# A change to a kernel

A Trainium2 kernel in Tile. Each change is traced through the code before it is run; then its result is given, and at the end why.

## The inputs

From the reference program:

~~~python
D_MODEL = 1024
BATCH = 1
SEQ = 2048
DEPTH = 1
EPS = 1e-6
CONV_WIDTH = 4
MIX_WIDTH = 2 * D_MODEL
ATT_HEAD_DIM = 64
ATT_WIDTH = MIX_WIDTH // 4
ATT_HEADS = ATT_WIDTH // ATT_HEAD_DIM
Q_BLOCK = 128
SSD_HEAD_DIM = 64
SSD_WIDTH = MIX_WIDTH // 2
SSD_HEADS = SSD_WIDTH // SSD_HEAD_DIM
SSD_GROUPS = 2
SSD_STATE = 128
SSD_CHUNK = 128
SSD_CONV_DIM = SSD_WIDTH + 2 * SSD_GROUPS * SSD_STATE
DT_MIN = 0.001
DT_MAX = 0.1
LRU_WIDTH = MIX_WIDTH // 4
LRU_BLOCKS = 8
LRU_BLOCK_DIM = LRU_WIDTH // LRU_BLOCKS
LRU_C = 8.0
IN_SIZES = (ATT_WIDTH, ATT_WIDTH, ATT_WIDTH, ATT_WIDTH, ATT_HEADS,
            SSD_WIDTH, SSD_CONV_DIM, SSD_HEADS,
            LRU_WIDTH, LRU_WIDTH)
D_IN = sum(IN_SIZES)
kernel_name = 'hymba_fox_ssd_rglru_hybrid'
_drawn_inputs = setup_inputs
def setup_inputs(seed: int = 0) -> dict:
    key = jax.random.key(seed)
    ks = jax.random.split(key, 24)
    f32 = jnp.float32
    L = DEPTH
    nrm = lambda k, s: jax.random.normal(k, s, f32)
    x = nrm(ks[0], (BATCH, SEQ, D_MODEL))
    norm_g = 1.0 + 0.05 * nrm(ks[1], (L, D_MODEL))
    w_in = nrm(ks[2], (L, D_MODEL, D_IN)) * D_MODEL ** -0.5
    q_norm_g = 1.0 + 0.05 * nrm(ks[3], (L, ATT_HEAD_DIM))
    k_norm_g = 1.0 + 0.05 * nrm(ks[4], (L, ATT_HEAD_DIM))
    forget_b = jax.random.uniform(ks[5], (L, ATT_HEADS), f32, minval=1.0, maxval=4.0)
    ssd_conv_w = nrm(ks[6], (L, CONV_WIDTH, SSD_CONV_DIM)) * CONV_WIDTH ** -0.5
    ssd_conv_b = 0.02 * nrm(ks[7], (L, SSD_CONV_DIM))
    dt0 = jnp.exp(jax.random.uniform(ks[8], (L, SSD_HEADS), f32) * (math.log(DT_MAX) - math.log(DT_MIN)) + math.log(DT_MIN))
    ssd_dt_bias = dt0 + jnp.log(-jnp.expm1(-dt0))
    ssd_a_log = jnp.log(jax.random.uniform(ks[9], (L, SSD_HEADS), f32, minval=1.0, maxval=16.0))
    ssd_d = 1.0 + 0.1 * nrm(ks[10], (L, SSD_HEADS))
    ssd_norm_g = 1.0 + 0.05 * nrm(ks[11], (L, SSD_WIDTH))
    lru_conv_w = nrm(ks[12], (L, CONV_WIDTH, LRU_WIDTH)) * CONV_WIDTH ** -0.5
    lru_conv_b = 0.02 * nrm(ks[13], (L, LRU_WIDTH))
    lru_w_a = nrm(ks[14], (L, LRU_BLOCKS, LRU_BLOCK_DIM, LRU_BLOCK_DIM)) * LRU_BLOCK_DIM ** -0.5
    lru_b_a = 0.02 * nrm(ks[15], (L, LRU_WIDTH))
    lru_w_x = nrm(ks[16], (L, LRU_BLOCKS, LRU_BLOCK_DIM, LRU_BLOCK_DIM)) * LRU_BLOCK_DIM ** -0.5
    lru_b_x = 0.02 * nrm(ks[17], (L, LRU_WIDTH))
    a_pow_c = jax.random.uniform(ks[18], (L, LRU_WIDTH), f32, minval=0.9, maxval=0.999)
    s = a_pow_c ** (1.0 / LRU_C)
    lru_lambda = jnp.log(s) - jnp.log1p(-s)
    w_out = nrm(ks[19], (L, MIX_WIDTH, D_MODEL)) * MIX_WIDTH ** -0.5
    return {'x': x, 'norm_g': norm_g, 'w_in': w_in, 'q_norm_g': q_norm_g, 'k_norm_g': k_norm_g,
            'forget_b': forget_b, 'ssd_conv_w': ssd_conv_w, 'ssd_conv_b': ssd_conv_b,
            'ssd_dt_bias': ssd_dt_bias, 'ssd_a_log': ssd_a_log, 'ssd_d': ssd_d,
            'ssd_norm_g': ssd_norm_g, 'lru_conv_w': lru_conv_w, 'lru_conv_b': lru_conv_b,
            'lru_w_a': lru_w_a, 'lru_b_a': lru_b_a, 'lru_w_x': lru_w_x, 'lru_b_x': lru_b_x,
            'lru_lambda': lru_lambda, 'w_out': w_out}
def setup_inputs(seed=0):
    import zlib
    import numpy as np
    out = dict(_drawn_inputs(seed))
    spreads = {}
    factors = {'q_norm_g': 8.0, 'k_norm_g': 8.0, 'ssd_conv_b': 3.497, 'lru_b_a': 64.0, 'lru_b_x': 52.417}
    for name, (base, spread) in spreads.items():
        noise = np.random.default_rng([zlib.crc32(name.encode()), seed]).standard_normal(out[name].shape)
        drawn = base * np.exp(spread * noise) if base else spread * noise
        out[name] = jnp.asarray(drawn.astype(out[name].dtype))
    for name, factor in factors.items():
        out[name] = (out[name] * factor).astype(out[name].dtype)
    return out
~~~

## The kernel

This version passes the check below. Parts that the changes do not touch are left out, as marked.

~~~python
from contextlib import ExitStack
import concourse.bass as bass
import concourse.tile as tile
from concourse import mybir
from concourse.masks import make_identity
from concourse._compat import with_exitstack
F32 = mybir.dt.float32
F32R = mybir.dt.float32r
I32 = mybir.dt.int32
BF16 = mybir.dt.bfloat16
AF = mybir.ActivationFunctionType
ALU = mybir.AluOpType
AX = mybir.AxisListType
PSUM = bass.MemoryType.PSUM
DRAM = bass.MemoryType.DRAM
P = 128
S = 2048
D = 1024
NT = S // P
KD = D // P
EPS = 1e-6
C_Q, C_K, C_V, C_ZA, C_F, C_ZS, C_X, C_DT, C_XL, C_ZL = (
    0, 512, 1024, 1536, 2048, 2056, 3080, 4616, 4632, 5144)
NEG = -1.0e30
NSL = 8
NQ = 4
QB = 5
FIRST = 12
RATE = 290
LEAD = 3
ZPOOL = True
LORD = "x0 x1 z0 g0 x2 z1 g1 x3 z2 z3 g2 g3"
LAG = 4
HP = 700
AHEAD = 1
AVL = 3
LT = 3
END = 14
MORE = 2
NDV = 3
UP, DOWN = (0, 1, 2, 3, 4, 5, 6, 7), (7, 6, 5, 4, 3, 2, 1, 0)
ORD = (DOWN,) + (UP,) * 6 + (DOWN,)
XB = 7
PB = (2, 3, 2, 1)
@with_exitstack
def hybrid_block(ctx, tc, x, norm_g, w_in, q_norm_g, k_norm_g, forget_b, ssd_conv_w, ssd_conv_b,
# ... lines 47 to 49 left out
    def tpool(**kw):
        if kw.get("space") is not DRAM:
            kw["reuse_waits"] = "tile"
        return tc.tile_pool(**kw)
    V, A, G, T = nc.vector, nc.scalar, nc.gpsimd, nc.tensor
    dma = nc.sync.dma_start
# ... lines 56 to 61 left out
    def dram(name, shape, dt=F32):
        return dp.tile(shape, dt, name=name, tag=name)
# ... lines 64 to 76 left out
    gt_d = [dram(f"gt_d{g}", [4, P, S]) for g in range(2)]
    at_d = dram("at_d", [4, P, S])
    lr_d = [dram(f"lr_d{m}", [P, S]) for m in range(4)]
    def ctile(name, shape, dt=F32):
        return cp.tile(shape, dt, name=name, tag=name)
    ident = ctile("ident", [P, P])
# ... lines 83 to 85 left out
    tri = ctile("tri", [P, P])
    G.affine_select(out=tri, in_=ones, pattern=[[1, P]], compare_op=ALU.is_ge, fill=0.0,
                    base=0, channel_multiplier=-1)
    drow = ctile("drow", [P, 16])
    G.dma_start(drow, ssd_d[0:1, :].partition_broadcast(P))
    NV = 102
# ... lines 92 to 95 left out
    CV = {}
    dt = ctile("dt", [P, NT, 16])
    etot = ctile("etot", [P, NT, 16])
    rsn = ctile("rsn", [P, NT, 2])
    lsp = ctile("lsp", [P, 4])
    nlsp = ctile("nlsp", [P, 4])
    def rsqrt(pool, y, v, n, tag):
        i1 = pool.tile([P, n], I32, name=f"{tag}_i", tag="rs_i")
        t = pool.tile([P, n], F32, name=f"{tag}_t", tag="rs_t")
        V.tensor_scalar(i1, v.bitcast(I32), 1, None, op0=ALU.logical_shift_right)
        V.tensor_scalar(y.bitcast(I32), i1, -1.0, float(0x5F3759DF), op0=ALU.mult, op1=ALU.add)
        for _ in range(3):
            V.tensor_tensor(t, y, v, op=ALU.mult)
            V.scalar_tensor_tensor(t, t, -0.5, y, op0=ALU.mult, op1=ALU.mult)
            V.scalar_tensor_tensor(y, t, 1.5, y, op0=ALU.add, op1=ALU.mult)
    def rsqrt1(pool, y, v, scale, tag):
        t = pool.tile([P, 1], F32, name=f"{tag}_t", tag="rs_t1")
        h = pool.tile([P, 1], F32, name=f"{tag}_h", tag="rs_h1")
        A.activation(t, v, AF.Sqrt, scale=scale, bias=eps)
        V.tensor_scalar(h, v, 0.5 * scale, 0.5 * EPS, op0=ALU.mult, op1=ALU.add)
        V.reciprocal(y, t)
        V.scalar_tensor_tensor(t, y, h, y, op0=ALU.mult, op1=ALU.mult)
        V.scalar_tensor_tensor(y, t, -1.5, y, op0=ALU.add, op1=ALU.mult)
    def softplus(pool, y, xin, shape, tag):
        def tmp(nm):
            return pool.tile(shape, F32, name=f"{tag}_{nm}", tag=f"sp_{nm}")
# ... lines 122 to 124 left out
        V.tensor_scalar(d, e, 1.0, None, op0=ALU.add)
        V.reciprocal(d, d)
        V.tensor_scalar(e, e, -1.0, 1.0, op0=ALU.mult, op1=ALU.add)
        V.tensor_tensor(e, e, d, op=ALU.mult)
        for _ in range(3):
            V.tensor_tensor(e, e, e, op=ALU.mult)
        V.tensor_scalar(d, e, 2.0, None, op0=ALU.add)
        V.reciprocal(d, d)
        V.tensor_tensor(e, e, d, op=ALU.mult)
        V.tensor_tensor(z2, e, e, op=ALU.mult)
# ... lines 135 to 137 left out
        V.scalar_tensor_tensor(p, p, 1.0, e, op0=ALU.add, op1=ALU.mult)
        V.tensor_scalar(ax, xin, 0.0, None, op0=ALU.max)
        V.scalar_tensor_tensor(y, p, 2.0, ax, op0=ALU.mult, op1=ALU.add)
# ... lines 141 to 143 left out
    psY = pb.enter_context(tpool(name="psY", bufs=3, space=PSUM))
# ... lines 145 to 149 left out
    for tb in range(4):
        up = upa if tb < 2 else upb
        uh.append([up.tile([P, 512], F32R, name=f"uh{tb}_{k}", tag=f"uh{tb}_{k}")
                   for k in range(KD)])
        ul.append([up.tile([P, 512], F32R, name=f"ul{tb}_{k}", tag=f"ul{tb}_{k}")
                   for k in range(KD)])
    gcount = [0]
    def weights(cols, rawp=wrp, eng=(V,)):
        n = sum(w for _, w in cols)
        i = gcount[0]
        gcount[0] += 1
        wh, wl = [], []
        for k in range(KD):
            raw = rawp.tile([P, n], F32, name=f"wr{i}_{k}", tag="wr")
            h = wp.tile([P, n], F32R, name=f"wh{i}_{k}", tag="wh")
            l = wp.tile([P, n], F32R, name=f"wl{i}_{k}", tag="wl")
            o = 0
            for c, w in cols:
                dma(raw[:, o:o + w], w_in[k * P:(k + 1) * P, c:c + w])
                o += w
            A.copy(h, raw)
            eng[k % len(eng)].tensor_tensor(l, raw, h.bitcast(F32), op=ALU.subtract)
            wh.append(h)
            wl.append(l)
        return wh, wl, n
    sgx = ExitStack()
    sg = sgx.enter_context(tpool(name="sg", bufs=1, side="right"))
    nacs, eacs, dec = (sg.tile([P, NT, 16], F32, name=nm) for nm in ("nacs", "eacs", "dec"))
# ... lines 178 to 181 left out
    with tpool(name="p0", bufs=2) as p0, tpool(name="p01", bufs=1) as p01, \
            tpool(name="px", bufs=XB) as px:
        xts = {}
        def load_x(t):
            xts[t] = px.tile([P, D], F32, name=f"xt{t}", tag="xt")
            dma(xts[t], xf[t * P:(t + 1) * P, :])
        ngr = p01.tile([8, P], F32, name="ngr")
# ... lines 189 to 194 left out
        pr = psY.tile([P, P], F32, name="pr", tag="Y")
        T.transpose(pr[:, 0:8], ngr, ident[0:8, 0:8])
        V.tensor_copy(ngc, pr[:, 0:8])
        rows = p01.tile([P, P], F32, name="rows")
        V.memset(rows, 0.0)
        r = 0
        def put(name, src, n):
            nonlocal r
            dma(rows[r:r + n, :], src)
            CV[name] = r
            r += n
# ... lines 206 to 221 left out
        def c1(name, i=0):
            j = CV[name] + i
            return cv[:, j:j + 1]
        dg = cvp.tile([P, 4, P], F32, name="dg", tag="stx")
        A.activation(p01.tile([P, 1], F32, name="tab"), eps, AF.Sqrt)
        def norm_x(tb):
            ss = p0.tile([P, 4], F32, name=f"ss{tb}", tag="ss")
            rs = p0.tile([P, 4], F32, name=f"rs{tb}", tag="rs")
            for i in range(4):
                t = tb * 4 + i
                if tb == 0 and i % 2:
                    sq = cv3.tile([P, D], BF16, name=f"sq{t}", tag="acc")
                    V.tensor_tensor_reduce(sq, xts[t], xts[t], 1.0, 0.0, ALU.mult, ALU.add,
                                           ss[:, i:i + 1])
                else:
                    sq = p01.tile([P, D], BF16, name=f"sq{t}", tag="sq")
# ... lines 238 to 255 left out
        for tb in range(4):
            if tb + AHEAD < 4:
                norm_x(tb + AHEAD)
            for k in range(KD):
                pt, tag = ((psY, "Y"), (pst, "pt"))[(tb * KD + k) % 5 % 2]
                pt = pt.tile([P, 512], F32, name=f"pu{tb}_{k}", tag=tag)
# ... lines 262 to 271 left out
            if tb == 0:
                pr = psY.tile([P, P], F32, name="pr2", tag="Y")
# ... lines 274 to 283 left out
    def proj_tok(w, t, name):
        wh, wl, n = w
        ps = psj.tile([P, 512], F32, name=name, tag="pj")
        h, l, sl = uh[t // 4], ul[t // 4], slice(t % 4 * P, t % 4 * P + P)
        for k in range(KD):
            T.matmul(ps[:, 0:n], h[k][:, sl], wh[k], start=(k == 0), stop=False)
            T.matmul(ps[:, 0:n], h[k][:, sl], wl[k], start=False, stop=False)
            T.matmul(ps[:, 0:n], l[k][:, sl], wh[k], start=False, stop=(k == KD - 1))
        return ps
    def proj_tok2(w, t2, name, space=None):
        wh, wl, n = w
        pp, tag = space or (psj, "pj")
        ps = pp.tile([P, 2, 256], F32, name=name, tag=tag)
        for k in range(KD):
            for i in range(2):
# ... lines 299 to 301 left out
                T.matmul(ps[:, i, :], h[k][:, sl], wh[k], start=(k == 0 and i == 0), stop=False,
                         skip_group_check=True)
                T.matmul(ps[:, i, :], h[k][:, sl], wl[k], start=False, stop=False,
                         skip_group_check=True)
                ins = T.matmul(ps[:, i, :], l[k][:, sl], wh[k], start=False, stop=last,
                               skip_group_check=True)
        anchor[0] = ins
        return ps
    anchor = [None, None]
    def proj_ch(w, m, tb, name):
        wh, wl, n = w
        ps = psj.tile([P, 512], F32, name=name, tag="pj")
        ms = slice(m * P, m * P + P)
        for k in range(KD):
            T.matmul(ps, wh[k][:, ms], uh[tb][k], start=(k == 0), stop=False)
            T.matmul(ps, wh[k][:, ms], ul[tb][k], start=False, stop=False)
            ins = T.matmul(ps, wl[k][:, ms], uh[tb][k], start=False, stop=(k == KD - 1))
        anchor[0] = ins
        return ps
    def group_v(vpool, g):
        cols = [(C_V + g * 256, 256)]
        if g == 0:
            cols += [(C_F, 8), (C_DT, 16)]
        w = weights(cols)
        for t2 in range(8):
            if g == 0:
                pss = [proj_tok(w, t2 * 2 + i, f"pv{g}_{t2 * 2 + i}") for i in range(2)]
            else:
                ps = proj_tok2(w, t2, f"pv{g}_{t2}")
                pss = [ps[:, i, :] for i in range(2)]
            for i, ps in enumerate(pss):
                t = t2 * 2 + i
                vs = vpool.tile([P, 4, P], F32R, name=f"vs{g}_{t}", tag="qk")
                pv = ps[:, 0:256].rearrange("p (h d) -> p h d", d=64)
                A.activation(vs[:, :, 64:128], pv, AF.Copy, scale=0.5)
                V.scalar_tensor_tensor(vs[:, :, 0:64], pv, 0.5, vs[:, :, 64:128].bitcast(F32),
                                       op0=ALU.mult, op1=ALU.subtract)
                if g == 0:
                    V.tensor_copy(etot[:, t, 0:8], ps[:, 256:264])
                    V.tensor_copy(dt[:, t, :], ps[:, 264:280])
                dma(v_d[t * P:(t + 1) * P, g * 4:g * 4 + 4, :], vs.bitcast(F32))
    def group_za(pool, vpool, g):
        w = weights([(C_ZA + g * 256, 256)])
        pend = []
        for tb in range(4):
            for mm in range(2):
                m = g * 2 + mm
                ps = proj_ch(w, mm, tb, f"pza{m}_{tb}")
                if g == 1 and tb == 2 and mm == 0:
                    anchor[1] = anchor[0]
                th = pool.tile([P, 512], F32, name=f"th{m}_{tb}", tag="sqq")
                A.activation(th, ps, AF.Tanh, scale=0.5)
                zt = vpool.tile([P, 512], F32, name=f"zt{m}_{tb}", tag="qk")
                V.scalar_tensor_tensor(zt, th, 1.0, ps, op0=ALU.add, op1=ALU.mult)
                for f in pend:
                    f()
                pend = [lambda zt=zt, m=m, tb=tb: dma(za_d[m][:, tb * 512:(tb + 1) * 512], zt)]
        for f in pend:
            f()
    def conv(pool, ps, prev, wname, bname, m, nm, ntile, acc, tag=""):
        rt = pool.tile([P, 515], F32, name=f"rt{nm}", tag="rt" + tag)
# ... lines 363 to 373 left out
    def gates(g1):
        dtb = g1.tile([P, 16], F32, name="dtb")
        alg = g1.tile([P, 16], F32, name="alg")
        fgb = g1.tile([P, 8], F32, name="fgb")
# ... lines 378 to 380 left out
        xd = g1.tile([P, NT, 16], F32, name="xd")
        V.tensor_tensor(xd, dt, dtb.unsqueeze(1).broadcast_to([P, NT, 16]),
                        op=ALU.add)
        fx = g1.tile([P, NT, 8], F32, name="fx")
# ... lines 385 to 390 left out
        adt2 = g1.tile([P, 256], F32, name="adt")
        adt = adt2.rearrange("p (a b) -> p a b", b=16)
        V.tensor_tensor(adt, dt, alg.unsqueeze(1).broadcast_to([P, NT, 16]), op=ALU.mult)
        acs2 = g1.tile([P, 256], F32, name="acs")
        pa = psY.tile([P, 512], F32, name="pacs", tag="Y")
# ... lines 396 to 399 left out
        pa = psY.tile([P, 512], F32, name="ptot", tag="Y")
# ... lines 401 to 406 left out
        V.tensor_tensor(dec, dec, dt, op=ALU.mult)
        ar = g1.tile([P, 2, P], F32, name="ar")
        for h in range(2):
            pq = psY.tile([P, 512], F32, name=f"par{h}", tag="Y")
# ... lines 411 to 415 left out
        lf = g1.tile([P, P], F32, name="lf")
        softplus(g1, lf, fx2, [P, P], "spf")
        V.tensor_scalar(lf, lf, -1.0, None, op0=ALU.mult)
        pc = psY.tile([P, 512], F32, name="pc", tag="Y")
        T.matmul(pc[:, 0:P], tri, lf, start=True, stop=True)
        cc = g1.tile([P, NT, 8], F32, name="cc")
        V.tensor_copy(cc.rearrange("p a b -> p (a b)"), pc[:, 0:P])
        pc = psY.tile([P, 512], F32, name="pc2", tag="Y")
        T.matmul(pc[:, 0:P], ones, lf, start=True, stop=True)
        tt = g1.tile([P, NT, 8], F32, name="tt")
# ... lines 426 to 430 left out
        pq = psY.tile([P, 512], F32, name="pct", tag="Y")
        T.transpose(pq[:, 0:P], cc.rearrange("p a b -> p (a b)"), ident)
        cr = g1.tile([P, P], F32, name="cr")
        V.tensor_copy(cr, pq[:, 0:P])
        ch = g1.tile([P, P], F32R, name="ch")
        cl = g1.tile([P, P], F32R, name="cl")
        V.tensor_copy(ch, cr)
        V.tensor_tensor(cl, cr, ch.bitcast(F32), op=ALU.subtract)
# ... lines 439 to 443 left out
    with tpool(name="cl", bufs=1) as cl, tpool(name="g1", bufs=1, side="right") as g1:
        for gq in range(6):
# ... lines 446 to 449 left out
            if gq == 3:
                ll = cl.tile([P, 4], F32, name="ll")
# ... lines 452 to 458 left out
            for tb in range(4):
                for mm in range(2):
# ... lines 461 to 463 left out
                    acc = cv3.tile([P, 512], F32, name=f"acc{nm}", tag="acc")
# ... lines 465 to 471 left out
                    if m < 10:
                        pt = pst.tile([P, 4, P], F32, name=f"ptx{nm}", tag="pt")
                        for i in range(4):
                            T.transpose(pt[:, i, :], acc[:, i * P:(i + 1) * P], ident)
                        st = cvp.tile([P, 4, P], F32, name=f"st{nm}", tag="stx")
# ... lines 477 to 486 left out
    def group_zs(gq):
        w = weights([(C_ZS + gq * 256, 256)], eng=(G, V))
        for t2 in range(8):
            ps = proj_tok2(w, t2, f"pzs{gq}_{t2}")
            zt = zp.tile([P, 2, 256], F32, name=f"zs{gq}_{t2}", tag="zs")
            A.activation(zt, ps, AF.Tanh, scale=0.5)
            V.scalar_tensor_tensor(zt, zt, 1.0, ps, op0=ALU.add, op1=ALU.mult)
            dst = zs_d[gq // 2][t2 * 256:(t2 + 1) * 256, (gq % 2) * 256:(gq % 2 + 1) * 256]
            dma(dst.rearrange("(i p) c -> p i c", p=P), zt)
    with tpool(name="lxs", bufs=2) as lxs, tpool(name="lp1", bufs=1) as lp1, tpool(name="lp", bufs=2) as pool:
        wbd = {}
        HB = 1024
        for m in range(4):
            w = weights([(C_XL + m * P, P), (C_ZL + m * P, P)], eng=(G, V))
            prev = [None]
            for nm, src in (("a", lru_w_a), ("x", lru_w_x)):
                wh = lp1.tile([P, P], F32R, name=f"bdh{nm}{m}", tag=f"bdh{nm}")
                wl = lp1.tile([P, P], F32R, name=f"bdl{nm}{m}", tag=f"bdl{nm}")
                wt = lp1.tile([P, P], F32, name=f"bd{nm}{m}", tag="bd")
# ... lines 506 to 513 left out
            def part(tb):
                return tb // 2, slice(tb % 2 * 512, tb % 2 * 512 + 512), f"l{m}_{tb}"
            def stage_x(tb):
                hb, sl, nm = part(tb)
                if tb % 2 == 0:
                    XC[hb] = pool.tile([P, HB], F32, name=f"XC{m}_{hb}", tag="XC")
                ps = proj_ch(w, 0, tb, f"pl{nm}")
                prev[0] = conv(pool, ps, prev[0], "lw", "lb", m, nm, 4, XC[hb][:, sl])
                xh = lxs.tile([P, 512], F32R, name=f"xh{nm}", tag="xh")
                xl = lxs.tile([P, 512], F32R, name=f"xl{nm}", tag="xl")
                A.copy(xh, XC[hb][:, sl])
                G.tensor_tensor(xl, XC[hb][:, sl], xh.bitcast(F32), op=ALU.subtract)
                xp[tb] = xh, xl
            def stage_z(tb):
                hb, sl, nm = part(tb)
                if tb % 2 == 0:
                    ZZ[hb] = lp1.tile([P, HB], F32, name=f"ZZ{m}_{hb}", tag="ZZ")
                pz = proj_ch(w, 1, tb, f"pz{nm}")
                t3 = pool.tile([P, 512], F32, name=f"tz{nm}", tag="t1")
# ... lines 533 to 540 left out
            def stage_g(tb):
                hb, sl, nm = part(tb)
                if tb % 2 == 0:
                    RA[hb] = pool.tile([P, HB], F32, name=f"RA{m}_{hb}", tag="RA")
                    MM[hb] = lp1.tile([P, HB], F32, name=f"MM{m}_{hb}", tag="MM")
                xc, ra, mm, zz = XC[hb], RA[hb], MM[hb], ZZ[hb]
                xh, xl = xp.pop(tb)
                def gate(k):
                    wh, wl = wbd[k, m]
                    pg = pst.tile([P, 512], F32, name=f"pg{k}{nm}", tag="pt")
                    T.matmul(pg, wh, xh, start=True, stop=False)
                    T.matmul(pg, wl, xh, start=False, stop=False)
                    T.matmul(pg, wh, xl, start=False, stop=True)
                    return pg
# ... lines 555 to 559 left out
                t1 = pool.tile([P, 512], F32, name=f"ti{nm}", tag="t1")
                A.activation(t1, pg, AF.Tanh, scale=0.5, bias=c1("bx", m))
                V.scalar_tensor_tensor(xc[:, sl], t1, 1.0, xc[:, sl], op0=ALU.add, op1=ALU.mult)
                t2 = pool.tile([P, 512], F32, name=f"tt{nm}", tag="t1")
# ... lines 564 to 575 left out
                hcol[0] = lp1.tile([P, 1], F32, name=f"hc{m}_{hb}", tag="hc")
# ... lines 577 to 583 left out
    group_zs(3)
    zpx.close()
    sx = ExitStack()
    s1 = sx.enter_context(tpool(name="s1", bufs=1, side="right"))
    s2 = sx.enter_context(tpool(name="s2", bufs=2, side="right"))
    state = [None, None]
    def ssd_unit(c, g):
        u = f"{c}_{g}"
        tsl = slice(c * P, (c + 1) * P)
        hs = slice(g * 8, g * 8 + 8)
        xs = s2.tile([P, 8, 64], F32, name=f"xs{u}", tag="xs")
        zz = s1.tile([P, 512], F32, name=f"zz{u}", tag="zz")
        bm = s2.tile([P, P], F32, name=f"bm{u}", tag="bm")
        bt = s2.tile([P, P], F32, name=f"bt{u}", tag="bt")
        ct = s2.tile([P, P], F32, name=f"ct{u}", tag="ct")
# ... lines 599 to 603 left out
        pc = psY.tile([P, 512], F32, name=f"cb{u}", tag="Y")
        T.matmul(pc[:, 0:P], bt, ct, start=True, stop=True)
        xd = s1.tile([P, 8, 64], F32, name=f"xd{u}", tag="xd")
        G.tensor_tensor(xd, xs, dt[:, c, hs].unsqueeze(2).broadcast_to([P, 8, 64]), op=ALU.mult)
        if c < NT - 1:
            xe = s1.tile([P, 8, 64], F32, name=f"xe{u}", tag="xe")
            G.tensor_tensor(xe, xs, dec[:, c, hs].unsqueeze(2).broadcast_to([P, 8, 64]),
                            op=ALU.mult)
        py = psY.tile([P, 512], F32, name=f"py{u}", tag="Y")
        for q in range(2):
            qs = slice(g * 8 + q * 4, g * 8 + q * 4 + 4)
            ab = s2.tile([P, 4, P], F32, name=f"ab{u}_{q}", tag="ab")
            dma(ab.rearrange("p h l -> p (h l)"),
                acs_d[c:c + 1, qs, :].rearrange("c h l -> c (h l)").partition_broadcast(P))
            G.affine_select(out=ab, in_=ab, pattern=[[0, 4], [1, P]], compare_op=ALU.is_ge,
                            fill=NEG, base=0, channel_multiplier=-1)
            for e in range(4):
                i = g * 8 + q * 4 + e
                A.activation(ab[:, e, :], ab[:, e, :], AF.Exp, bias=nacs[:, c, i:i + 1])
            V.tensor_tensor(ab, ab, pc[:, 0:P].unsqueeze(1).broadcast_to([P, 4, P]),
                            op=ALU.mult)
            for e in range(4):
                o = (q * 4 + e) * 64
                T.matmul(py[:, o:o + 64], ab[:, e, :], xd[:, q * 4 + e, :], start=True, stop=True)
        y = s2.tile([P, 8, 64], F32, name=f"y{u}", tag="y")
        y2 = y.rearrange("p h d -> p (h d)")
        G.tensor_tensor(xs, xs, drow[:, hs].unsqueeze(2).broadcast_to([P, 8, 64]), op=ALU.mult)
        V.tensor_tensor(y2, py, xs.rearrange("p h d -> p (h d)"), op=ALU.add)
        if state[g] is not None:
            po = psY.tile([P, 512], F32, name=f"po{u}", tag="Y")
            T.matmul(po, ct, state[g].rearrange("p h d -> p (h d)"), start=True, stop=True)
            yo = s1.tile([P, 8, 64], F32, name=f"yo{u}", tag="yo")
            V.tensor_tensor(yo, po.rearrange("p (h d) -> p h d", d=64),
                            eacs[:, c, hs].unsqueeze(2).broadcast_to([P, 8, 64]), op=ALU.mult)
            V.tensor_tensor(y, y, yo, op=ALU.add)
        V.tensor_tensor(y2, y2, zz, op=ALU.mult)
        sq = s1.tile([P, 512], F32, name=f"sqy{u}", tag="yo")
        A.activation(sq, y2, AF.Square, accum_out=rsn[:, c, g:g + 1])
        if c < NT - 1:
            pn = psY.tile([P, 512], F32, name=f"pn{u}", tag="Y")
            T.matmul(pn, bm, xe.rearrange("p h d -> p (h d)"), start=True, stop=True)
            if state[g] is None:
                st = s1.tile([P, 8, 64], F32, name=f"st{u}", tag=f"st{g}")
                V.tensor_copy(st.rearrange("p h d -> p (h d)"), pn)
            else:
                st = state[g]
                G.tensor_tensor(st, st, etot[:, c, hs].unsqueeze(2).broadcast_to([P, 8, 64]),
                                op=ALU.mult)
                V.tensor_tensor(st.rearrange("p h d -> p (h d)"), st.rearrange("p h d -> p (h d)"),
                                pn, op=ALU.add)
            state[g] = st
        def store():
            pt = psY.tile([P, 4, P], F32, name=f"pty{u}", tag="Y")
            for i in range(4):
                T.transpose(pt[:, i, :], y2[:, i * P:(i + 1) * P], ident)
            yt = s1.tile([P, 4, P], F32, name=f"yt{u}", tag="yt")
            A.copy(yt, pt)
            dma(gt_d[g][:, :, tsl].rearrange("i p t -> p i t"), yt)
        return store
    store = None
    for c in range(NT):
        for g in range(2):
            nxt = ssd_unit(c, g)
            if store is not None:
                store()
            store = nxt
    store()
    rs2 = rsn.rearrange("p a b -> p (a b)")
    V.tensor_scalar(rs2, rs2, 1.0 / 512.0, 4.0 * EPS, op0=ALU.mult, op1=ALU.add)
    rsv = s1.tile([P, NT * 2], F32, name="rsv")
    V.tensor_copy(rsv, rs2)
    rsqrt(s2, rs2, rsv, NT * 2, "rg")
    sx.close()
    sgx.close()
    cx = ExitStack()
    kc = cx.enter_context(tpool(name="kc", bufs=1, side="right"))
    kvA = cx.enter_context(tpool(name="kvA", bufs=1, side="right"))
    units = [(h, sb) for h in range(8) for sb in ORD[h]]
    zm = kc.tile([P, 640], F32, name="zm")
    G.memset(zm, 0.0)
    G.affine_select(out=zm[:, 512:640], in_=zm[:, 512:640], pattern=[[-1, P]],
                    compare_op=ALU.is_ge, fill=-NEG, base=0, channel_multiplier=1)
    onr = kc.tile([P, 65], F32R, name="onr")
    G.memset(onr[:, 0:64].bitcast(F32), 0.0)
    G.memset(onr[:, 64:65].bitcast(F32), 1.0)
    idr = kc.tile([P, P], F32R, name="idr")
    V.tensor_copy(idr, ident)
    zmt = kc.tile([P, P], F32R, name="zmt")
    V.tensor_scalar(zmt, tri, NEG, -NEG, op0=ALU.mult, op1=ALU.add)
    q3s, qxs = [], []
    def make_q(pool):
        i = len(q3s)
        q3 = pool.tile([P, 512], F32R, name=f"q3{i}")
        G.memset(q3[64:128, :].bitcast(F32), 0.0)
        G.memset(q3[64:66, :].bitcast(F32), 1.0)
        q3s.append(q3)
        qxs.append(pool.tile([P, 512], F32R, name=f"qx{i}"))
    for i in range(2):
        make_q(kc)
    k2s = {}
    def make_k2(b):
        k2 = (kvB if b else kvA).tile([P, S], F32R, name=f"k2{b}")
        G.memset(k2[64:128, :].bitcast(F32), 0.0)
        G.memset(k2[96:97, :].bitcast(F32), -1.0)
        k2s[b] = k2
    make_k2(0)
    heads = {}
    qs_ = {}
    def load_head(h):
        p, b = divmod(h, 2)
        hs = slice(b * 64, b * 64 + 64)
        pool = kvB if b else kvA
        k2 = k2s[b]
        kx = pool.tile([P, S], F32R, name=f"kx{h}", tag="kx")
        vv = pool.tile([P, NT, 130], F32R, name=f"vv{h}", tag="vv")
        dma(k2[0:64, :].bitcast(F32), qk_d["k", "h", p][hs, :])
        dma(k2[64:66, :].bitcast(F32), c_d[h].rearrange("i t l -> i (t l)"))
        dma(kx[0:64, :].bitcast(F32), qk_d["k", "l", p][hs, :])
        dma(kx[64:128, :].bitcast(F32), qk_d["k", "h", p][hs, :])
        dma(vv[:, :, 0:128].bitcast(F32), v_d[:, h, :].rearrange("(t p) c -> p t c", p=P))
        G.memset(vv[:, :, 128:130].bitcast(F32), 1.0)
        heads[h] = k2, kx, vv
    def load_q(j):
        h, sb = units[j]
        p, b = divmod(h, 2)
        hs = slice(b * 64, b * 64 + 64)
        q3, qx = q3s[j // 2 % 3], qxs[j // 2 % 3]
        sb -= sb % 2
        qs = slice(sb * 256, sb * 256 + 512)
        dma(q3[0:64, :].bitcast(F32), qk_d["q", "h", p][hs, qs])
        dma(qx[0:64, :].bitcast(F32), qk_d["q", "h", p][hs, qs])
        dma(qx[64:128, :].bitcast(F32), qk_d["q", "l", p][hs, qs])
        qs_[j // 2] = q3, qx
    def load_wo(ws, k0, half, last, behind=()):
        pl = [(k0 + i, n) for i in range(4) for n in range(2)]
        tags = [f"u{p}{half}_{k}" for k in range(KD) for p in "hl"]
        raw = {}
        def load(j):
            k, n = pl[j]
            if j + 1 < len(pl):
                raw[j] = [upa.tile([P, 512], F32, name=f"wor{k}_{n}", tag=tags[2 * j + 3])]
            else:
                raw[j] = last(f"wor{k}_{n}")
            m = 512 // len(raw[j])
            for i, r in enumerate(raw[j]):
                put = dma(r, w_out[k * P:(k + 1) * P, n * 512 + i * m:n * 512 + (i + 1) * m])
                if behind:
                    tc.add_manual_dep(put.ins, behind[-1].ins.name, mybir.DependencyInfo(
                        mybir.DependencyClass.NoSync, mybir.DependencyReason.DATA))
        load(0)
        yield
        for j, (k, n) in enumerate(pl):
            if j + 1 < len(pl):
                load(j + 1)
            h = upa.tile([P, 512], F32R, name=f"woh{k}_{n}", tag=tags[2 * j])
            l = upa.tile([P, 512], F32R, name=f"wol{k}_{n}", tag=tags[2 * j + 1])
            m = 512 // len(raw[j])
            for i, r in enumerate(raw[j]):
                hc, lc = h[:, i * m:(i + 1) * m], l[:, i * m:(i + 1) * m]
                if 4 <= k < 12:
                    g = c1("sg", k - 4)
                    A.activation(hc, r, AF.Copy, scale=g)
                    V.scalar_tensor_tensor(lc, r, g, hc.bitcast(F32), op0=ALU.mult,
                                           op1=ALU.subtract)
                else:
                    A.copy(hc, r)
                    V.tensor_tensor(lc, r, hc.bitcast(F32), op=ALU.subtract)
            ws[k, n] = (h, l)
            yield
    with tpool(name="ap", bufs=2) as pool, tpool(name="ap1", bufs=1) as ap1, \
            tpool(name="qkp", bufs=QB) as qkp:
        for p in range(4):
            w = weights([(C_Q + p * P, P), (C_K + p * P, P)])
            for th in range(8 // NQ):
                ss = pool.tile([P, NQ, 8], F32, name=f"sqk{p}_{th}", tag="sqk")
                rs = pool.tile([P, NQ, 8], F32, name=f"rqk{p}_{th}", tag="rqk")
                qks = []
                for i in range(NQ):
                    t2 = th * NQ + i
                    qk = qkp.tile([P, 2, 256], F32, name=f"qk{p}_{t2}", tag="qk")
# ... lines 784 to 786 left out
                    sq = ap1.tile([P, 2, 256], F32, name=f"sq{p}_{t2}", tag="sqq")
# ... lines 788 to 793 left out
                for i, qk in enumerate(qks):
# ... lines 795 to 798 left out
                    pt = pst.tile([P, 2, 256], F32, name=f"ptq{p}_{t2}", tag="pt")
# ... lines 800 to 804 left out
                    for j, (wn, gn) in enumerate((("q", "qg"), ("k", "kg"))):
                        sh = pool.tile([P, 256], F32R, name=f"sth{p}_{t2}_{j}", tag="sth")
                        sl = pool.tile([P, 256], F32R, name=f"stl{p}_{t2}_{j}", tag="stl")
# ... lines 808 to 816 left out
            if p == 2:
                load_head(0)
                load_q(0)
    ws = [{}, {}, {}, {}]
    for _ in load_wo(ws[0], 12, 0, lambda nm: [
            wrp.tile([P, 256], F32, name=f"{nm}_{i}", tag="wr") for i in range(2)]):
        pass
    pb.close()
    pcx = ExitStack()
    o2 = cx.enter_context(tpool(name="o2", bufs=2))
# ... lines 827 to 833 left out
    kvB = cx.enter_context(tpool(name="kvB", bufs=1))
# ... lines 835 to 840 left out
    mzs = [a1.tile([P, 97], F32, name=f"mz{i}") for i in range(4)]
    for mz in mzs:
        G.memset(mz, 0.0)
    U = [{} for _ in units]
    marks = {"P": [], "A": [], "V": []}
    def maxima(j):
# ... lines 847 to 849 left out
        def first():
            if j % 2 and j + 1 < len(units):
                load_q(j + 1)
            za = a5.tile([64, 256], F32, name=f"za{j}", tag="za")
            u["za"] = za
            p, b = divmod(h, 2)
            dma(za, za_d[p][b * 64:b * 64 + 64, sb * 256:(sb + 1) * 256])
            if j % 8 == 4 and h < 7:
                load_head(h + 1)
        def chunk(i, c0):
# ... lines 860 to 866 left out
            if c0 == 0 and nc_ > 1:
                u["mc"] = a2.tile([P, 4], F32, name=f"mc{j}_{i}", tag="mc")
            ps = psS.tile([P, 512], F32, name=f"S{j}_{i}_{c0}", tag="S")
            T.matmul(ps[:, 0:w], q3[0:96, o:o + P], k2[0:96, c0:c0 + w], start=True, stop=True)
            to = col if nc_ == 1 else u["mc"][:, c0 // 512:c0 // 512 + 1]
            if c0 + w == n:
                jk = a1.tile([P, 512], BF16, name=f"jk{j}_{i}", tag="jk")
# ... lines 874 to 884 left out
    def flip(j, pm):
        h, sb = units[j]
        q3 = qs_[j // 2][0]
        o = (sb % 2) * 256
        T.transpose(pm[0:97, :], mzs[j % 4], ident)
        A.copy(q3[96:97, o:o + P], pm[64:65, :])
        A.copy(q3[96:97, o + P:o + 256], pm[96:97, :])
    def score(j, kp):
        h, sb = units[j]
        u = U[j]
        k2, kx, vv = heads[h]
        q3, qx = qs_[j // 2]
        o = (sb % 2) * 256
        last = kp == sb
        n = 384 if last else 512
        pt = psT.tile([P, 512], F32, name=f"T{j}_{kp}", tag="T")
# ... lines 901 to 912 left out
        ph = a5.tile([P, 512], F32R, name=f"ph{j}_{kp}", tag="ph")
        pl = a5.tile([P, 512], F32R, name=f"pl{j}_{kp}", tag="pl")
        marks["A"].append(A.activation(ph[:, 0:n], pt[:, 0:n], AF.Exp, scale=-1.0))
        A.activation(pt[:, 0:n], pt[:, 0:n], AF.Exp, scale=-1.0)
        marks["V"].append(V.tensor_tensor(pl[:, 0:n], pt[:, 0:n], ph[:, 0:n].bitcast(F32),
                                          op=ALU.subtract))
        u[kp] = ph, pl
        e = ph.bitcast(F32)
        if not last:
            if kp == 0:
                u["acc"] = e
            elif kp == 1:
                acc = a2.tile([P, 512], F32, name=f"ac{j}", tag="ac")
# ... lines 926 to 930 left out
        w = a2.tile([P, 256], F32, name=f"w{j}", tag="w")
# ... lines 932 to 937 left out
        u["ah"] = a2.tile([P, 256], F32R, name=f"ah{j}", tag="ah")
        u["al"] = a2.tile([P, 256], F32R, name=f"al{j}", tag="al")
# ... lines 940 to 942 left out
    def av(j, kp):
# ... lines 944 to 946 left out
        if kp == 0:
            u["O"] = psO.tile([P, 512], F32, name=f"O{j}", tag="O")
# ... lines 949 to 959 left out
    def finish(j):
# ... lines 961 to 965 left out
        to = a2.tile([64, 256], F32, name=f"to{j}", tag="to")
        su = a3.tile([1, 256], F32, name=f"su{j}", tag="su")
# ... lines 968 to 975 left out
        def store():
            dma(at_d[p][b * 64:b * 64 + 64, cs], u["za"])
            dma(s_d[qt, h:h + 1, :].rearrange("i o t -> o i t"),
                su.rearrange("o (i t) -> o i t", i=2))
            if h < 7:
                return
            sr = a1.tile([16, P], F32, name=f"sr{j}", tag="sr")
            dma(sr, s_d[qt].rearrange("i h t -> (i h) t"))
            V.reciprocal(sr, sr)
            dma(r_d[qt].rearrange("i h t -> (i h) t"), sr)
            later(lambda: ready.add(sb), 4)
# ... lines 987 to 989 left out
    def mix(t, k0, kind):
        tsl = slice(t * P, (t + 1) * P)
        mh = o2.tile([P, 4, P], F32R, name=f"mh{t}_{k0}", tag="mh")
        ml = o2.tile([P, 4, P], F32R, name=f"ml{t}_{k0}", tag="ml")
        mt = o2.tile([P, 4, P], F32, name=f"mt{t}_{k0}", tag="mt")
        if kind == "att":
            dma(mt, at_d[:, :, tsl].rearrange("i p t -> p i t"))
            rb = o4.tile([P, 4, P], F32, name=f"rb{t}", tag="xr")
# ... lines 998 to 1010 left out
        G.tensor_tensor(ml, mt, mh.bitcast(F32), op=ALU.subtract)
        return mh, ml
    def half(t, n, i, parts, xr):
        k0, kind = SEQ[i]
        mh, ml = parts
        ps = pso["P"].tile([P, 512], F32, name=f"po{t}_{n}_{k0}", tag="P")
# ... lines 1017 to 1028 left out
    SEQ = ((12, "lru"), (8, 1), (4, 0), (0, "att"))
# ... lines 1030 to 1032 left out
    def later(f, n=2):
        if clock[0] is None:
            f()
        else:
            late.append((clock[0] + n, f))
    def run_late(t):
        clock[0] = t
        while late and (t is None or late[0][0] <= t):
            late.pop(0)[1]()
    def wo_last(nm):
        return [o4.tile([P, 512], F32, name=nm, tag="xr")]
    loads = []
    def sweeps():
        for i in range(2):
            more = load_wo(ws[i + 1], SEQ[i + 1][0], 1 - i, wo_last, loads)
            xrs = {}
            def load_xr(j):
                t, n = divmod(j, 2)
                if t < NT:
                    xrs[j] = o4.tile([P, 512], F32, name=f"xr{t}_{n}_{i}", tag="xr")
                    loads.append(dma(xrs[j], (pt_d if i else xf)[
                        t * P:(t + 1) * P, n * 512:n * 512 + 512]))
            load_xr(0)
            cur = mix(0, *SEQ[i])
            for t in range(NT):
                nxt = mix(t + 1, *SEQ[i]) if t + 1 < NT else None
                for n in range(2):
                    load_xr(t * 2 + n + 1)
                    xr = xrs.pop(t * 2 + n)
                    yield from half(t, n, i, cur, xr)
                    def store(xr=xr, t=t, n=n):
                        dma(pt_d[t * P:(t + 1) * P, n * 512:n * 512 + 512], xr)
                    if t < NT - 1:
# ... lines 1066 to 1074 left out
        xs = {}
# ... lines 1076 to 1082 left out
        for w, (t, i) in enumerate(work):
            tsl = slice(t * P, (t + 1) * P)
            if i == 2:
                xs[t] = o3.tile([P, D], F32, name=f"xo{t}", tag="xo")
# ... lines 1087 to 1105 left out
    with tc.high_priority(offset=HP), tc.issue_after(anchor[1].ins):
# ... lines 1107 to 1111 left out
        flip(0, psS.tile([P, P], F32, name="pm0", tag="S"))
    count = [0, FIRST]
    def fill(ins):
        count[0] += 1
        marks["P"].append(ins)
        want = FIRST + count[0] * RATE // 288 + MORE * max(0, count[0] - 288 + END)
        while want > count[1]:
            with ExitStack() as behind:
                for m in marks.values():
                    behind.enter_context(tc.issue_after(m[max(0, len(m) - 1 - LAG)].ins))
                if next(filler):
                    break
            count[1] += 1
    tasks = [(j, kp) for j, (h, sb) in enumerate(units) for kp in range(sb + 1)]
    begin = [tasks.index((j, 0)) for j in range(len(units))]
# ... lines 1127 to 1133 left out
        ins = None
# ... lines 1135 to 1151 left out
    for _ in filler:
        pass
    cx.close()
_INS = ['x', 'norm_g', 'w_in', 'q_norm_g', 'k_norm_g', 'forget_b', 'ssd_conv_w', 'ssd_conv_b',
        'ssd_dt_bias', 'ssd_a_log', 'ssd_d', 'ssd_norm_g', 'lru_conv_w', 'lru_conv_b', 'lru_w_a',
        'lru_b_a', 'lru_w_x', 'lru_b_x', 'lru_lambda', 'w_out']
_OUTS = [((1, 2048, 1024), 'float32')]
def kernel(**inputs):
# ... lines 1160 to 1166 left out
    for name in _INS:
        a = _np.ascontiguousarray(inputs[name])
        arrays[f"in_{name}_dram"] = a
        args.append(nc.dram_tensor(f"in_{name}_dram", a.shape, _mybir.dt.from_np(a.dtype), kind="ExternalInput").ap())
    for i, (shape, dtype) in enumerate(_OUTS):
        dt = _mybir.dt.from_np(_np.dtype(dtype))
        args.append(nc.dram_tensor(f"out_{i}_dram", shape, dt, kind="ExternalOutput").ap())
# ... lines 1174 to 1179 left out
~~~

## The check

Each version is built for the chip and then run in the instruction-level simulator with its race detector on. The run must end, and the outputs must be finite and agree with the reference within bounds. A version can fail by a data race, a semaphore race, a deadlock, NaN or inf, wrong values, a read of memory that it has not written, or a refusal by the build. The simulator fills memory that was never written with NaN and refuses most reads of bytes that still belong to an earlier tile. Tile gives a tile its slot at its first write; tiles of one tag take their slots in the order in which the code first writes them, while other ready work may be reordered; a deadlock over slots is found when the kernel is built.

## Change 1, to the kernel above

~~~diff
--- before.py
+++ after.py
@@ -41,6 +41,7 @@
 UP, DOWN = (0, 1, 2, 3, 4, 5, 6, 7), (7, 6, 5, 4, 3, 2, 1, 0)
 ORD = (DOWN,) + (UP,) * 6 + (DOWN,)
 XB = 7
+SPAN = 184
 PB = (2, 3, 2, 1)
 @with_exitstack
 def hybrid_block(ctx, tc, x, norm_g, w_in, q_norm_g, k_norm_g, forget_b, ssd_conv_w, ssd_conv_b,
@@ -153,11 +154,21 @@
                    for k in range(KD)])
         ul.append([up.tile([P, 512], F32R, name=f"ul{tb}_{k}", tag=f"ul{tb}_{k}")
                    for k in range(KD)])
+    anchor = [None, None]
+    between = [None]
+    def tick(ins):
+        if between[0] is not None:
+            between[0](ins)
     gcount = [0]
     def weights(cols, rawp=wrp, eng=(V,)):
         n = sum(w for _, w in cols)
         i = gcount[0]
         gcount[0] += 1
+        if between[0] is not None:
+            with tc.high_priority(offset=HP):
+                return split_weights(cols, rawp, eng, i, n)
+        return split_weights(cols, rawp, eng, i, n)
+    def split_weights(cols, rawp, eng, i, n):
         wh, wl = [], []
         for k in range(KD):
             raw = rawp.tile([P, n], F32, name=f"wr{i}_{k}", tag="wr")
@@ -305,9 +316,10 @@
                          skip_group_check=True)
                 ins = T.matmul(ps[:, i, :], l[k][:, sl], wh[k], start=False, stop=last,
                                skip_group_check=True)
+            if k % 2:
+                tick(ins)
         anchor[0] = ins
         return ps
-    anchor = [None, None]
     def proj_ch(w, m, tb, name):
         wh, wl, n = w
         ps = psj.tile([P, 512], F32, name=name, tag="pj")
@@ -316,6 +328,8 @@
             T.matmul(ps, wh[k][:, ms], uh[tb][k], start=(k == 0), stop=False)
             T.matmul(ps, wh[k][:, ms], ul[tb][k], start=False, stop=False)
             ins = T.matmul(ps, wl[k][:, ms], uh[tb][k], start=False, stop=(k == KD - 1))
+            if k % 2:
+                tick(ins)
         anchor[0] = ins
         return ps
     def group_v(vpool, g):
@@ -586,8 +600,9 @@
     sx = ExitStack()
     s1 = sx.enter_context(tpool(name="s1", bufs=1, side="right"))
     s2 = sx.enter_context(tpool(name="s2", bufs=2, side="right"))
+    s4 = sx.enter_context(tpool(name="s4", bufs=4, side="right"))
     state = [None, None]
-    def ssd_unit(c, g):
+    def ssd_unit(c, g, before):
         u = f"{c}_{g}"
         tsl = slice(c * P, (c + 1) * P)
         hs = slice(g * 8, g * 8 + 8)
@@ -609,10 +624,10 @@
             xe = s1.tile([P, 8, 64], F32, name=f"xe{u}", tag="xe")
             G.tensor_tensor(xe, xs, dec[:, c, hs].unsqueeze(2).broadcast_to([P, 8, 64]),
                             op=ALU.mult)
-        py = psY.tile([P, 512], F32, name=f"py{u}", tag="Y")
+        abs_ = []
         for q in range(2):
             qs = slice(g * 8 + q * 4, g * 8 + q * 4 + 4)
-            ab = s2.tile([P, 4, P], F32, name=f"ab{u}_{q}", tag="ab")
+            ab = s4.tile([P, 4, P], F32, name=f"ab{u}_{q}", tag="ab")
             dma(ab.rearrange("p h l -> p (h l)"),
                 acs_d[c:c + 1, qs, :].rearrange("c h l -> c (h l)").partition_broadcast(P))
             G.affine_select(out=ab, in_=ab, pattern=[[0, 4], [1, P]], compare_op=ALU.is_ge,
@@ -622,19 +637,27 @@
                 A.activation(ab[:, e, :], ab[:, e, :], AF.Exp, bias=nacs[:, c, i:i + 1])
             V.tensor_tensor(ab, ab, pc[:, 0:P].unsqueeze(1).broadcast_to([P, 4, P]),
                             op=ALU.mult)
-            for e in range(4):
-                o = (q * 4 + e) * 64
-                T.matmul(py[:, o:o + 64], ab[:, e, :], xd[:, q * 4 + e, :], start=True, stop=True)
-        y = s2.tile([P, 8, 64], F32, name=f"y{u}", tag="y")
-        y2 = y.rearrange("p h d -> p (h d)")
-        G.tensor_tensor(xs, xs, drow[:, hs].unsqueeze(2).broadcast_to([P, 8, 64]), op=ALU.mult)
-        V.tensor_tensor(y2, py, xs.rearrange("p h d -> p (h d)"), op=ALU.add)
+            abs_.append(ab)
+        yield
+        last[1]()
         if state[g] is not None:
             po = psY.tile([P, 512], F32, name=f"po{u}", tag="Y")
             T.matmul(po, ct, state[g].rearrange("p h d -> p (h d)"), start=True, stop=True)
             yo = s1.tile([P, 8, 64], F32, name=f"yo{u}", tag="yo")
             V.tensor_tensor(yo, po.rearrange("p (h d) -> p h d", d=64),
                             eacs[:, c, hs].unsqueeze(2).broadcast_to([P, 8, 64]), op=ALU.mult)
+        yield
+        py = psY.tile([P, 512], F32, name=f"py{u}", tag="Y")
+        for q, ab in enumerate(abs_):
+            for e in range(4):
+                o = (q * 4 + e) * 64
+                T.matmul(py[:, o:o + 64], ab[:, e, :], xd[:, q * 4 + e, :], start=True, stop=True)
+            yield
+        y = s2.tile([P, 8, 64], F32, name=f"y{u}", tag="y")
+        y2 = y.rearrange("p h d -> p (h d)")
+        G.tensor_tensor(xs, xs, drow[:, hs].unsqueeze(2).broadcast_to([P, 8, 64]), op=ALU.mult)
+        V.tensor_tensor(y2, py, xs.rearrange("p h d -> p (h d)"), op=ALU.add)
+        if state[g] is not None:
             V.tensor_tensor(y, y, yo, op=ALU.add)
         V.tensor_tensor(y2, y2, zz, op=ALU.mult)
         sq = s1.tile([P, 512], F32, name=f"sqy{u}", tag="yo")
@@ -652,63 +675,36 @@
                 V.tensor_tensor(st.rearrange("p h d -> p (h d)"), st.rearrange("p h d -> p (h d)"),
                                 pn, op=ALU.add)
             state[g] = st
+        before()
         def store():
             pt = psY.tile([P, 4, P], F32, name=f"pty{u}", tag="Y")
             for i in range(4):
                 T.transpose(pt[:, i, :], y2[:, i * P:(i + 1) * P], ident)
             yt = s1.tile([P, 4, P], F32, name=f"yt{u}", tag="yt")
             A.copy(yt, pt)
-            dma(gt_d[g][:, :, tsl].rearrange("i p t -> p i t"), yt)
-        return store
-    store = None
-    for c in range(NT):
-        for g in range(2):
-            nxt = ssd_unit(c, g)
-            if store is not None:
-                store()
-            store = nxt
-    store()
-    rs2 = rsn.rearrange("p a b -> p (a b)")
-    V.tensor_scalar(rs2, rs2, 1.0 / 512.0, 4.0 * EPS, op0=ALU.mult, op1=ALU.add)
-    rsv = s1.tile([P, NT * 2], F32, name="rsv")
-    V.tensor_copy(rsv, rs2)
-    rsqrt(s2, rs2, rsv, NT * 2, "rg")
-    sx.close()
-    sgx.close()
+            last[1] = lambda: dma(gt_d[g][:, :, tsl].rearrange("i p t -> p i t"), yt)
+        last[0] = store
+    last = [lambda: None, lambda: None]
+    def ssd_steps():
+        for c in range(NT):
+            for g in range(2):
+                yield from ssd_unit(c, g, last[0])
+                yield
+        last[1]()
+        last[0]()
+        last[1]()
+        rs2 = rsn.rearrange("p a b -> p (a b)")
+        V.tensor_scalar(rs2, rs2, 1.0 / 512.0, 4.0 * EPS, op0=ALU.mult, op1=ALU.add)
+        rsv = s1.tile([P, NT * 2], F32, name="rsv")
+        V.tensor_copy(rsv, rs2)
+        rsqrt(s2, rs2, rsv, NT * 2, "rg")
     cx = ExitStack()
-    kc = cx.enter_context(tpool(name="kc", bufs=1, side="right"))
-    kvA = cx.enter_context(tpool(name="kvA", bufs=1, side="right"))
     units = [(h, sb) for h in range(8) for sb in ORD[h]]
-    zm = kc.tile([P, 640], F32, name="zm")
-    G.memset(zm, 0.0)
-    G.affine_select(out=zm[:, 512:640], in_=zm[:, 512:640], pattern=[[-1, P]],
-                    compare_op=ALU.is_ge, fill=-NEG, base=0, channel_multiplier=1)
-    onr = kc.tile([P, 65], F32R, name="onr")
-    G.memset(onr[:, 0:64].bitcast(F32), 0.0)
-    G.memset(onr[:, 64:65].bitcast(F32), 1.0)
-    idr = kc.tile([P, P], F32R, name="idr")
-    V.tensor_copy(idr, ident)
-    zmt = kc.tile([P, P], F32R, name="zmt")
-    V.tensor_scalar(zmt, tri, NEG, -NEG, op0=ALU.mult, op1=ALU.add)
-    q3s, qxs = [], []
-    def make_q(pool):
-        i = len(q3s)
-        q3 = pool.tile([P, 512], F32R, name=f"q3{i}")
-        G.memset(q3[64:128, :].bitcast(F32), 0.0)
-        G.memset(q3[64:66, :].bitcast(F32), 1.0)
-        q3s.append(q3)
-        qxs.append(pool.tile([P, 512], F32R, name=f"qx{i}"))
-    for i in range(2):
-        make_q(kc)
-    k2s = {}
-    def make_k2(b):
-        k2 = (kvB if b else kvA).tile([P, S], F32R, name=f"k2{b}")
-        G.memset(k2[64:128, :].bitcast(F32), 0.0)
-        G.memset(k2[96:97, :].bitcast(F32), -1.0)
-        k2s[b] = k2
-    make_k2(0)
+    kp_ = {}
     heads = {}
     qs_ = {}
+    q3s, qxs = [], []
+    k2s = {}
     def load_head(h):
         p, b = divmod(h, 2)
         hs = slice(b * 64, b * 64 + 64)
@@ -734,6 +730,41 @@
         dma(qx[0:64, :].bitcast(F32), qk_d["q", "h", p][hs, qs])
         dma(qx[64:128, :].bitcast(F32), qk_d["q", "l", p][hs, qs])
         qs_[j // 2] = q3, qx
+    kc = kvA = kvB = zm = onr = idr = zmt = None
+    def make_q(pool):
+        i = len(q3s)
+        q3 = pool.tile([P, 512], F32R, name=f"q3{i}")
+        G.memset(q3[64:128, :].bitcast(F32), 0.0)
+        G.memset(q3[64:66, :].bitcast(F32), 1.0)
+        q3s.append(q3)
+        qxs.append(pool.tile([P, 512], F32R, name=f"qx{i}"))
+    def make_k2(b):
+        k2 = (kvB if b else kvA).tile([P, S], F32R, name=f"k2{b}")
+        G.memset(k2[64:128, :].bitcast(F32), 0.0)
+        G.memset(k2[96:97, :].bitcast(F32), -1.0)
+        k2s[b] = k2
+    def begin():
+        nonlocal kc, kvA, zm, onr, idr, zmt
+        sx.close()
+        sgx.close()
+        kc = cx.enter_context(tpool(name="kc", bufs=1, side="right"))
+        kvA = cx.enter_context(tpool(name="kvA", bufs=1, side="right"))
+        zm = kc.tile([P, 640], F32, name="zm")
+        G.memset(zm, 0.0)
+        G.affine_select(out=zm[:, 512:640], in_=zm[:, 512:640], pattern=[[-1, P]],
+                        compare_op=ALU.is_ge, fill=-NEG, base=0, channel_multiplier=1)
+        onr = kc.tile([P, 65], F32R, name="onr")
+        G.memset(onr[:, 0:64].bitcast(F32), 0.0)
+        G.memset(onr[:, 64:65].bitcast(F32), 1.0)
+        idr = kc.tile([P, P], F32R, name="idr")
+        V.tensor_copy(idr, ident)
+        zmt = kc.tile([P, P], F32R, name="zmt")
+        V.tensor_scalar(zmt, tri, NEG, -NEG, op0=ALU.mult, op1=ALU.add)
+        for i in range(2):
+            make_q(kc)
+        make_k2(0)
+        load_head(0)
+        load_q(0)
     def load_wo(ws, k0, half, last, behind=()):
         pl = [(k0 + i, n) for i in range(4) for n in range(2)]
         tags = [f"u{p}{half}_{k}" for k in range(KD) for p in "hl"]
@@ -772,6 +803,18 @@
             yield
     with tpool(name="ap", bufs=2) as pool, tpool(name="ap1", bufs=1) as ap1, \
             tpool(name="qkp", bufs=QB) as qkp:
+        ssd = ssd_steps()
+        done = [0, 0]
+        def scan(ins):
+            done[0] += 1
+            while done[1] >= 0 and done[1] * SPAN < done[0] * 160:
+                done[1] += 1
+                with tc.high_priority(offset=HP), tc.issue_after(ins.ins):
+                    if next(ssd, 0) == 0:
+                        done[1] = -1
+                if done[1] < 0:
+                    begin()
+        between[0] = scan
         for p in range(4):
             w = weights([(C_Q + p * P, P), (C_K + p * P, P)])
             for th in range(8 // NQ):
@@ -814,9 +857,7 @@
                 group_v(qkp, 1)
             elif p > 1:
                 group_za(ap1, qkp, p - 2)
-            if p == 2:
-                load_head(0)
-                load_q(0)
+        between[0] = None
     ws = [{}, {}, {}, {}]
     for _ in load_wo(ws[0], 12, 0, lambda nm: [
             wrp.tile([P, 256], F32, name=f"{nm}_{i}", tag="wr") for i in range(2)]):
~~~

### Trace

1. The diff, hunk by hunk.
 - `SPAN = 184` is a new constant.
 - `anchor` moves up. `between`, `tick` and a `high_priority` path in `weights` are new (tags `wr`, `wh`, `wl`).
 - `proj_tok2` and `proj_ch` call `tick(ins)` on odd `k`.
 - `s4` (bufs=4, right) takes over tag `ab`.
 - `ssd_unit` becomes a generator. `py` (tag `Y`) is now written after `po`.
 - `store` is split into transposes plus copy, and a DMA kept in `last[1]`.
 - Constants, `kc`, `kvA`, `load_head(0)` and `load_q(0)` move into `begin()`.
 - The p loop drives the SSD steps through `scan`.

2. Does the generator finish before `between[0] = None`? One unit yields after the `ab` loop, after `po`, twice in the `py` loop, and once in `ssd_steps`: 5 yields. 32 units give 160, so call 161 ends it.
 - Tick 1: `0 < 160`, one step. Then `184 < 160` is false.
 - Tick 2: `184 < 320`, second step.
 - Middle trip, tick 100: steps run while `done[1]*184 < 16000`, which leaves done[1] at 87.
 - Step 161 needs `160*184 < done[0]*160`, so done[0] = 185.
 - `group_za` gives 8 × 4 = 32 ticks at p=2 and again at p=3. `group_v(qkp, 1)` gives 8 × 4 = 32.
 - The Q/K projection call is in left-out lines. With w of 256 columns and [P, 2, 256] tiles over eight t2, `proj_tok2` would give 32 per p, or 128.
 - The sum is 224, above 185. Tick 185 then falls in p=3, after 32 × 3 + 32 + 32 = 160.

3. Does `next(ssd, 0) == 0` mistake a yield for the end? A bare `yield` returns None, and `None == 0` is false. The default 0 sets `done[1] = -1`, and the `while` stops on `done[1] >= 0`. `begin()` therefore runs once, outside both contexts.

4. Are all names bound before use?
 - `kc = kvA = kvB = zm = onr = idr = zmt = None` precedes `nonlocal`, and `begin` assigns all but `kvB`, which is set later as before.
 - `begin = [tasks.index(...)]` rebinds the name only after the scan phase.
 - `last` in `ssd_unit` is the two-entry list. The `last` in `score` and `load_wo` is local or a parameter.
 - `yo` is bound under the first `state[g] is not None` and read under the second. `state[g]` changes only at `state[g] = st`, after both.

5. Is every output of the SSD stored exactly once? `ssd_unit(c, g, last[0])` captures the previous unit's `store`.
 - Unit 0: `before` is the empty lambda, then last[0] = store0.
 - Unit 1: its `last[1]()` is empty; its `before()` writes yt0 and sets last[1] to DMA0.
 - Unit 2: `last[1]()` issues DMA0, and its end writes yt1.
 - Unit 31: issues DMA29, writes yt30. The tail runs `last[1]()` (DMA30), `last[0]()` (yt31), `last[1]()` (DMA31).
 Thirty-two DMAs go out, none twice. The deferred DMA reads `yt` with bufs=1, but DMA k is written in the code before yt k+1, so the old slot has its reader before the new write.

6. Reordered uses within a unit.
 - `y` (bufs=2): y_k is last read by transposes at the end of unit k+1; y_{k+2} comes later, so two slots suffice.
 - `yo` and `sqy` share tag `yo`, bufs=1: `V.tensor_tensor(y, y, yo)` reads before `sq` is written, and the next unit's `yo` follows `sq`.
 - `xd` (bufs=1) is now read two steps later by the `py` matmuls, still before the next unit writes it. `xe` is read by `pn` in the same unit.
 - `xs` is scaled in place after `xd` and `xe` have read it, as the order of the lines shows.
 - `po` reads `state[g]` before the GpSimd and Vector update. Tile carries that write-after-read.
 Values are therefore those of the old formula.

7. Can tag `Y` (3 slots) deadlock? A unit first writes `cb`, `po`, `py`, `pn`, `pty` in that order. `cb` is freed by the `ab` multiplies, `po` by `yo`, `py` by `y2`, `pn` by the state update or copy, `pty` by `A.copy(yt, pt)`. None of these waits on a later `Y` tile. If the unseen Q/K call passes `space=(psY, "Y")`, one projection tile adds to a held `py` and then `pn`: three. `pty` comes after `pn` is released. Code order can run, and one tag's first writes keep it.

8. Can the added edges make a cycle? `tc.issue_after(ins.ins)` ties SSD TensorE instructions to a matmul already written, so edges point backwards. No projection matmul waits for SSD. `tick` fires inside an accumulation group, but the SSD matmuls go to other PSUM tiles. The Trainium skill's PSUM page says a `first_mm` clears bits only over the 2 KiB bank of its output, and each of these tiles is a whole bank, so the open projection sum keeps its bits.

9. Does raising `weights` by HP break slots? `wr`, `wh` and `wl` are still written in code order, and a reuse waits on earlier readers (the copy and subtract for `wr`, matmuls for `wh` and `wl`) that precede it in the code. The priority has no say over dependencies.

10. Does moving the head-0 loads read unwritten DRAM? `load_head(0)` reads `qk_d[..., 0]`, `v_d[:, 0, :]` and `c_d[0]`. At tick 185 in p=3, pair 0 has long been written in the code. Head 0 of `v_d` comes from `group_v` with g=0, which must precede `gates` because it writes `dt`; its call is in left-out lines. `q3` and `k2` get their memsets in `begin` before the loads.

11. Pools. `sx` then `sgx` close on the right while `ap`, `ap1`, `qkp` stay open; nothing printed puts these three on the right. After the final step no SSD access is written. `cx` still receives `kc` and `kvA` before `o2` and `kvB`.
 Space beside `ap`: the printed SSD tiles are sg 3072, s1 14464, s2 about 11776, s4 8192, together 37504 bytes. Formerly `kc` about 12064 and `kvA` 24704 stood there, 36768. Growth is about 0.7 KiB, and the full total cannot be formed from the printed lines.

12. Weighing. No printed line yields a race, a stale read or a cycle. The remaining risks are space in the `ap` phase and the unseen Q/K call that sets the tick count. The riskiest new access is the deferred read of the single `yt` slot, closed by `last[1]()` standing in each unit before `before()`. The forecast is that the version passes.

Verdict before the run: it passes the check (chance of passing: 83 in 100).

### Result

The version passed the check. It also gave the right result on a Trainium2 chip.

## Why change 1 passed

A near version produced NaN or inf:

~~~text
NonfiniteError: gt_d0_95 has 65536 nan elements, 100%
~~~

From that version to this one:

~~~diff
--- before.py
+++ after.py
@@ -691,4 +691,5 @@
                 yield from ssd_unit(c, g, last[0])
                 yield
+        last[1]()
         last[0]()
         last[1]()
~~~

The place that could most easily break is the tail of `ssd_steps`, because a store is now spread over later units. `store` writes `yt` and puts its DMA in `last[1]`, and each unit begins its second part with `last[1]()`. When unit 31 ends, its `before()` has run unit 30's `store`, so `last[1]` holds unit 30's DMA and `last[0]` holds unit 31's `store`. The first tail line `last[1]()` issues DMA 30 before `last[0]()` replaces the entry, and the second issues DMA 31.

The near version lacks that first line. There `last[0]()` overwrites the pending DMA, so unit 30 (`c` = 15, `g` = 0) is never stored. Its share of `gt_d[0]` is 4 × 128 × 128 = 65536 elements. The message gives that count for `gt_d0`, all NaN. It does not name the chunk, but the last one is the likely one. The deciding rule comes from the code, since the lambda is overwritten before it is called. The checker's NaN fill of unwritten memory shows it. On a chip the chunk would stay unwritten as well (not run).

The trace in hindsight. The forecast was right. Step 5 decided it: it counts 32 DMAs, "none twice", and names `last[1]()` (DMA30) in the tail, the line that the near version lacks. Recounts agree: 161 calls end the generator, tick 185 is reached in p=3 after 160, and the SSD tiles add up to 37504 bytes against 36768. Step 12 names the per-unit `last[1]()` as the closing line, while the tail call is the one that the near run tests. Steps 2, 7, 8 and 10 lean on the unseen Q/K call, on a guessed `space` argument or on the unseen first `group_v` call. The pass settles for the simulator the open doubts about space, tick count and tag `Y`; the chip run also gave the right result.

To carry over. When a change defers a store into a one-entry slot that the next producer overwrites, write out the tail by unit number and check that the pending entry is called before each overwrite and once after the last one.
